# A change to a kernel

A Trainium2 kernel in raw Bass. Each change is traced through the code before it is run; then its result is given, and at the end why.

## The inputs

From the reference program:

~~~python
D_MODEL = 1024
BATCH = 1
SEQ = 256
DEPTH = 2
HG_HEADS = 4
HG_KDIM = 128
HG_VDIM = 128
HG_CHUNK = 64
ATT_GROUPS = ((128, 1), (512, 4), (2048, 16))
N_GROUPS = 3
ATT_HEADS = 4
ATT_DIM = 128
ROPE_THETA = 500000.0
ROPE_DIM = ATT_DIM // 4
D_FF = 4 * D_MODEL
EPS = 1e-6
HG_QK_W = HG_HEADS * HG_KDIM
HG_V_W = HG_HEADS * HG_VDIM
ATT_W = ATT_HEADS * ATT_DIM
ATT_QKV_W = 3 * N_GROUPS * ATT_W
SPLITS = (HG_QK_W, HG_QK_W, HG_V_W, HG_V_W, ATT_QKV_W, D_MODEL, D_MODEL)
N_IN = HG_QK_W + HG_QK_W + HG_V_W + HG_V_W + ATT_QKV_W + D_MODEL + D_MODEL
PLE_DIM = 256
HEAD_DIM = 64
DIFF_HEADS = 4
DIFF_QK = 2 * HEAD_DIM
DIFF_V = 2 * HEAD_DIM
FOX_HEADS = 4
FOX_DIM = HEAD_DIM
RET_HEADS = 4
RET_DIM = HEAD_DIM
WA = DIFF_HEADS * DIFF_V
WB = FOX_HEADS * FOX_DIM
WC = RET_HEADS * RET_DIM
MIX_WIDTH = WA + WB + WC
IN_SIZES = (DIFF_HEADS * DIFF_QK, DIFF_HEADS * DIFF_QK, WA, WB, WB, WB, FOX_HEADS, WC, WC, WC, WC)
IN_COLS = sum(IN_SIZES)
Q_BLOCK = 128
RET_CHUNK = 128
def setup_inputs(seed=0):
    out = dict(first_inputs(seed))
    for name, value in second_inputs(seed + 1).items():
        if name != "x":
            out[name + "_2"] = value
    return out
def setup_inputs(seed=0):
    import zlib
    import numpy as np
    out = dict(_drawn_inputs(seed))
    spreads = {}
    factors = {'ple_norm_2': 3.126, 'norm1_g': 3.14, 'hg_norm_g': 2.84, 'lambda_q2_2': 4.423}
    for name, (base, spread) in spreads.items():
        noise = np.random.default_rng([zlib.crc32(name.encode()), seed]).standard_normal(out[name].shape)
        drawn = base * np.exp(spread * noise) if base else spread * noise
        out[name] = __import__('jax').numpy.asarray(drawn.astype(out[name].dtype))
    for name, factor in factors.items():
        out[name] = (out[name] * factor).astype(out[name].dtype)
    return out
~~~

## The kernel

This version passes the check below. Parts that the changes do not touch are left out, as marked.

~~~python
import itertools
import numpy as np
import concourse.bass as bass
from concourse import mybir
from contextlib import ExitStack
F32 = mybir.dt.float32
F32R = mybir.dt.float32r
BF16 = mybir.dt.bfloat16
I8 = mybir.dt.int8
U32 = mybir.dt.uint32
ALU = mybir.AluOpType
ACT = mybir.ActivationFunctionType
AX = mybir.AxisListType
P = 128
T = 2
D = 1024
# ... lines 17 to 21 left out
FF2, FE, NE = 2816, 3584, 8
# ... lines 23 to 27 left out
    def at(self, *key):
        return self.sem, self.place[key]
    def inc(self, *key):
        assert self.keys[self.n] == key, (self.sem.name, self.keys[self.n], key)
        self.n += 1
        return self.sem, 1
# ... lines 34 to 38 left out
    def at(self, *key):
        return self.whole.at(self.name, *key)
    def inc(self, *key):
        return self.whole.inc(self.name, *key)
# ... lines 43 to 45 left out
    def inc(self):
        self.n += 1
        return self.sem, 1
    def now(self):
        return self.sem, self.n
class Lane:
    def __init__(self, pieces, split, late=False):
        self.pieces, self.split, self.late = pieces, split, late
        self.piece = self.cut = 0
# ... lines 55 to 68 left out
    def tick(self):
        for g in list(self.side):
            if next(g, "end") == "end":
                self.side.remove(g)
        self.rest()
# ... lines 74 to 79 left out
    def up(self, key, nk=2):
        for kp in range(nk):
            i = self.take((key, kp))
            for t in range(T):
                yield i, kp, t
                if t == 0 and self.fine:
                    self.tick()
            if kp < nk - 1:
                self.tick()
    def down(self, key, nk):
        for kp in range(nk):
            i = self.take((key, kp))
            yield i, kp
            self.tick()
    def soft(self, n, lc, beat, ready, score, turn, value):
        line, begun = [None] * (lc + 1), 0
        while begun < n or any(x is not None for x in line):
            done, turned = line[lc], line[lc - 1]
# ... lines 98 to 132 left out
def plan(dr):
# ... lines 134 to 136 left out
    def up(key, w, c0, n, K=D):
        for kp in range(K // 512):
            out.append(((key, kp), rows(w, kp, c0, n), 4, n))
    def down(key, w, r0, K):
        for kp in range(K // 256):
            out.append(((key, kp), w[r0 + kp * 256:r0 + kp * 256 + 256, :].rearrange("(k p) n -> p k n", p=P), 2, D))
    def mlp(key, gate, upw, dn, F):
        ng = -(-F // 512)
        for n in range(ng + 1):
            w = min(512, F - n * 512)
            if n < ng:
                if gate is not None:
                    up((key, "g", n), gate, n * 512, w)
                up((key, "u", n), upw, n * 512, w)
            if n:
                down((key, "d", n - 1), dn, (n - 1) * 512, min(512, F - (n - 1) * 512))
# ... lines 153 to 165 left out
        for kp in range(2):
# ... lines 167 to 186 left out
def program(nc, dr, cf, cb, ci, out):
    ctx = ExitStack()
    with ctx:
# ... lines 190 to 193 left out
        def sig(name, *keys):
            if len(keys) == 1 and isinstance(keys[0], list):
                return Sig(sem("s_" + name), keys[0])
            return Sig(sem("s_" + name), itertools.product(*[range(k) if isinstance(k, int) else k for k in keys]))
        PS = ctx.enter_context(nc.psum_tensor("PS", [P, 8, 512], F32))
# ... lines 199 to 201 left out
        XTH = sb("XTH", [P, 8, 256], F32R)
        XTL = sb("XTL", [P, 8, 256], F32R)
        HTH = sb("HTH", [P, 4, 256], F32R)
        HTL = sb("HTL", [P, 4, 256], F32R)
        RTH = sb("RTH", [P, 8, 8], F32R)
        RTL = sb("RTL", [P, 8, 8], F32R)
        X = sb("X", [P, T, D])
        XN = sb("XN", [P, T, D])
        AR = sb("AR", [P, 16384])
# ... lines 211 to 217 left out
        sm = sb("sm", [P, 256])
# ... lines 219 to 256 left out
        HM = ar(15360, 1024).rearrange("p (t n) -> p t n", t=2)
# ... lines 258 to 282 left out
        SGT = ar(2560, 2048).rearrange("p (t n) -> p t n", t=2)
# ... lines 284 to 302 left out
        G2 = ar(7168, 256).rearrange("p (t j) -> p t j", t=2)
        PC2 = ar(7424, 256).rearrange("p (t j) -> p t j", t=2)
        PT2 = ar(7680, 256)
        LB, OMB, lt = sm[:, 0:4], sm[:, 4:8], sm[:, 8:32]
# ... lines 307 to 312 stand in the diff
        for l in range(2):
            for key, ap, n in ((("n1", l), dr["norm1_g"], 8), (("n2", l), dr["norm2_g"], 8), (("nm", l), dr["norm_mix_2"], 8),
                               (("nf", l), dr["norm_ffn_2"], 8), (("pn", l), dr["ple_norm_2"], 8),
                               (("hb", l), dr["hg_lower_bounds"], 4), (("hn", l), dr["hg_norm_g"], 4),
                               (("sub", l), dr["diff_subln_2"], 1), (("rg", l), dr["ret_gn_2"], 2)):
                if key != ("n1", 0):
# ... lines 319 to 323 left out
        def gc(key, c=0, n=1):
            return G[:, rows[key][0] + c:rows[key][0] + c + n]
        PIECES = plan(dr)
        NP = len(PIECES)
        first, final = {}, {}
        for i, ((key, kp), _, _, _) in enumerate(PIECES):
# ... lines 330 to 337 left out
        wl = sig("wl", NP, 2)
        wdone = sig("wdone", NP)
        tops = {("m1", 0), ("m1", 1), ("m2", 0)}
        tdone = sig("tdone", [(i,) for key, i in sorted(final.items(), key=lambda x: x[1])
                              if key[0] != "moe" and (key[0] not in tops or key[1] != "d" or key[2] == (5 if key[0][0] == "m2" else 7))])
        def acc(key, t):
            return wdone.at(final[key]) if t else tdone.at(final[key])
# ... lines 345 to 360 left out
        rsd = sig("rsd", roots)
        mean = sig("mean", states[0] + states[1] + [("two", 1)] + tails[0] + tails[1])
        rs0 = sig("rs0", 1)
        xadd = sig("xadd", [(s, l, j, t) for s, l in (("o1", 0), ("m1", 0), ("o1", 1), ("m1", 1), ("o2", 0), ("m2", 0), ("pg", 0),
# ... lines 365 to 378 left out
        tasks = [(1, l, i) for l in range(2) for i in range(8)] + [(2, l, i) for l in range(2) for i in range(12)]
        att = [sig(x, tasks) for x in ("scored", "masked", "maxed", "exped", "turned", "copied", "valued")]
        (sc1, smk1, mx1, ex1, tr1a, pa1, pv1), (sc2, smk2, mx2, ex2, tr2, pa2, pv2) = ([x.part(b) for x in att] for b in (1, 2))
        tr1b, pd1 = (sig(x, [(l, i) for l in range(2) for i in range(4, 8)]) for x in ("tr1b", "pd1"))
# ... lines 383 to 391 stand in the diff
        e2 = sig("e2", 2, ("vf", "qkb", "qa", "ka", "va", "qkc", "vgc"), 2)
        H2X = ("qb", "kb", "qa", "ka", "qkc")
        hx2, q2h, q2v, rot2 = sig("hx2", 2, H2X, 2), sig("q2h", 2, H2X), sig("q2v", 2, H2X[:-1]), sig("rot2", 2, 2)
        rcp2, dp2 = sig("rcp2", 2, 12), sig("dp2", 2, range(4, 12))
# ... lines 396 to 431 left out
        def sync():
# ... lines 433 to 439 left out
            for cut in range(NP + 1):
# ... lines 441 to 443 left out
                if cut == moe_end + 1:
                    yield
                    i = 0
                    for e in range(NE):
                        for n in range(FE // 512):
                            cs = slice(n * 512, n * 512 + 512)
# ... lines 450 to 591 left out
        def tensor():
# ... lines 593 to 595 left out
            turned = [None] * 4
            def bank(b):
                if free[b] is not None:
                    pe.wait_ge(*free[b])
                    free[b] = None
# ... lines 601 to 604 left out
            def pair(o, lh, ll, c, a, b, k, start, stop, second=None, fresh=None):
                fresh = turned[c] if fresh is None else fresh
# ... lines 607 to 618 left out
                pe.wait_ge(*fresh[1])
# ... lines 620 to 630 left out
            def piece(i):
                _, _, nb, n = PIECES[i]
                return [f[:, i % WR, 0:nb * n].rearrange("p (k n) -> p k n", k=nb) for f in (WH, WL)]
            def blocks(w, c=slice(None)):
                return [w[:, k, c] for k in range(w.shape[1])]
            def group(key, n, nk=2, k0=0, banks=(4, 5)):
                for i, kp, t in lane.up(key, nk):
                    a, b = piece(i)
                    if t == 0:
                        pe.wait_ge(*wl.at(i, 0))
                    if kp == 0:
                        bank(banks[t])
                    for k in (0, 2):
                        if t == 0 and k == 2:
                            pe.wait_ge(*wl.at(i, 1))
                        m = pair(PS[:, banks[t], 0:n], *xt(t), (k0 + kp * 4 + k) // 2, blocks(a), blocks(b), k,
                                 kp == 0 and k == 0, kp == nk - 1 and k == 2)
                    if t == 1:
                        m.then_inc(*wdone.inc(i))
# ... lines 650 to 655 stand in the diff
                    pe.wait_ge(*wl.at(i, 0))
                    for j in range(2):
                        for t in range(T):
                            if begin and kp == 0:
                                bank(b0 + 2 * t + j)
                            js, ts = slice(j * 512, j * 512 + 512), slice(t * P, t * P + P)
                            m = pair(PS[:, b0 + 2 * t + j, :], lambda c: lh[:, c, ts], lambda c: ll[:, c, ts], kp, blocks(a, js),
                                     blocks(b, js), 0, begin and kp == 0, end and kp == nk - 1,
                                     wl.at(i, 1) if (j, t) == (0, 0) else None, fresh[kp] if fresh and (j, t) == (0, 0) else ())
                            if (j, t) == (1, 1):
                                m.then_inc(*wdone.inc(i))
                            elif (j, t) == (0, 1) and end and kp == nk - 1:
                                m.then_inc(*tdone.inc(i))
                            yield kp, j, t
            def half(key, src, h, ready, s0=None, nch=4, b0=6):
                s0 = 4 * h if s0 is None else s0
                for r in range(nch // 2):
                    if ready[r] is not None:
                        pe.wait_ge(*ready[r])
                    bank(b0 + r)
                    for c in range(2):
                        for t in range(T):
                            cc = s0 + 2 * r + c
                            m = pe.transpose(PS[:, b0 + r, c * 256 + t * P:c * 256 + t * P + P], src[:, t, cc * P:cc * P + P], ident)
                    m.then_inc(*tx.inc(*key, h, r))
                    free[b0 + r] = xl.at(*key, h, r)
                    if key[0] != "pt":
                        turned[2 * h + r] = xh.at(*key, h, r), xl.at(*key, h, r)
# ... lines 684 to 792 left out
            def mlp_turn(s, l, n):
                pe.wait_ge(*mu.at(s, l, n, 1))
                for r in range(1 if (s, n) == ("m2", 5) else 2):
                    bank(6 + r)
                    for c in range(2):
                        for t in range(T):
                            m = pe.transpose(PS[:, 6 + r, c * 256 + t * P:c * 256 + t * P + P],
                                             HM[:, t, (2 * r + c) * P:(2 * r + c) * P + P], ident)
# ... lines 801 to 830 stand in the diff
            pe.wait_ge(ld_i, 16)
            pe.wait_ge(ld_g0, 16)
            pe.transpose(PS[:, 7, 0:8], G0, ident[0:8, 0:8]).then_inc(*gt.inc(0))
            free[7] = gcol.at(0)
            half(("n1", 0), X, 0, ((ld_x, 16), None))
            for l in range(2):
# ... lines 837 to 868 left out
                for n in range(2):
                    for kp, t in group(("out1", l, n), 512):
                        if (n, kp, t) == (0, 0, 0):
                            half(("ny", l), XN, 1, (yy.at(l, 1, 1), None))
                        if (n, kp, t) == (1, 0, 1):
                            half(("n2", l), X, 0, (xadd.at("o1", l, 0, 1), None))
# ... lines 875 to 884 stand in the diff
                if dst_rot:
                    yield
                pe.wait_ge(*(rot2.at(l, 1) if dst_rot else e2.at(l, name, 1)))
                for b in range(2):
                    bank(6 + b)
# ... lines 890 to 921 left out
            def attend2(l):
# ... lines 923 to 926 left out
                def score(i):
                    kind, t, pr = place(i)
                    nk = (t + 1) * P
# ... lines 930 to 955 left out
                def value(i):
                    kind, t, pr = place(i)
# ... lines 958 to 1028 left out
            def experts():
# ... lines 1030 to 1171 left out
                down = [lane.take((("moe", "d", NE - 1, FE // 512 - 1), kp)) for kp in range(2)]
# ... lines 1173 to 1195 left out
            def fallback():
# ... lines 1197 to 1201 left out
                for e in range(NE):
# ... lines 1203 to 1217 left out
                    for n in range(FE // 512):
# ... lines 1219 to 1237 left out
                        for kp in range(2):
                            pe.wait_ge(ld_o[i % 2], 16 * (i // 2 + 1))
                            wb = WB[:, i % 2, :].rearrange("p (k n) -> p k n", k=2)
                            for j in range(2):
                                for k in range(2):
                                    m = pe.matmul(PS[:, 2 + j, :], HT2[:, 2 * kp + k, :], wb[:, k, j * 512:j * 512 + 512],
                                                  start=n == 0 and kp + k == 0, stop=n == FE // 512 - 1 and kp + k == 2,
                                                  skip_group_check=True)
# ... lines 1246 to 1255 left out
            for l in range(2):
# ... lines 1257 to 1300 left out
                for n in range(2):
# ... lines 1302 to 1304 left out
                    pe.wait_ge(*wl.at(i, 0))
                    for t in range(T):
                        bank(bk + t)
                        for k in (0, 2):
                            if (t, k) == (0, 2):
                                pe.wait_ge(*wl.at(i, 1))
# ... lines 1311 to 1313 left out
                    m.then_inc(*wdone.inc(i))
# ... lines 1315 to 1319 left out
                for n in range(2):
# ... lines 1321 to 1323 left out
                    pe.wait_ge(*wl.at(i, 0))
                    for t in range(T):
                        for k in (0, 2):
                            if (t, k) == (0, 2):
                                pe.wait_ge(*wl.at(i, 1))
                            m = pair(PS[:, bk + t, :], *xt(t), 2 + k // 2, blocks(a), blocks(b), k, False, k == 2)
                        if t == 0:
                            m.then_inc(*tdone.inc(i))
                        else:
                            m.then_inc(*wdone.inc(i))
                        if (n, t) == (1, 0):
                            half(("nf", l), X, 0, (xadd.at("o2", l, 0, 1), None))
# ... lines 1336 to 1342 stand in the diff
                half(("pn", 0), X, 0, (xadd.at("m2", 0, 0, 1), None))
                pe.wait_ge(*xl.at("pt", 0, 0, 0))
                for kp, j, t in group_down(("pp", 0), 1, PTH, PTL, True, True):
                    pass
                for n in range(2):
                    for kp, t in group(("pg", 0, n), 512):
# ... lines 1349 to 1360 left out
            for t in range(T):
                bank(t)
                for kp, i in enumerate(last):
                    a, b = piece(i)
                    if t == 0:
                        pe.wait_ge(*wl.at(i, 0))
                    for k in range(4):
                        kk = kp * 4 + k
                        if (t, k) == (0, 2):
                            pe.wait_ge(*wl.at(i, 1))
                        m = mm3(PS[:, t, :], XTH[:, kk, t * P:t * P + P], XTL[:, kk, t * P:t * P + P], a[:, k, :], b[:, k, :],
                                kk == 0, kk == 7)
                    if t:
                        m.then_inc(*wdone.inc(i))
                    elif kp:
                        m.then_inc(*tdone.inc(i))
        def scalar():
# ... lines 1378 to 1389 left out
            def half(key, h, gains, hi=XTH, nch=4, b0=6):
                for r in range(nch // 2):
                    d0, pv = 4 * h + 2 * r, PS[:, b0 + r, :].rearrange("p (c m) -> p c m", c=2)
                    act.wait_ge(*tx.at(*key, h, r))
                    if gains[2 * r] is None:
                        act.copy(hi[:, d0:d0 + 2, :], pv).then_inc(*xh.inc(*key, h, r))
                    else:
                        act.activation(hi[:, d0, :], pv[:, 0, :], ACT.Copy, scale=gains[2 * r])
                        act.activation(hi[:, d0 + 1, :], pv[:, 1, :], ACT.Copy, scale=gains[2 * r + 1]).then_inc(*xh.inc(*key, h, r))
            def gain4(key, h):
                return [gc(key, 4 * h + c) for c in range(4)]
            def norm(key, x0, x1):
                for t, x in enumerate((x0, x1)):
                    if x is not None:
                        act.wait_ge(*x)
                    m = act.activation(XN[:, t, :], X[:, t, :], ACT.Square, scale=D ** -0.5, accum_out=ss[:, t:t + 1])
                m.then_inc(*ssq.inc(*key))
# ... lines 1407 to 1437 left out
            def hgrn(l):
# ... lines 1439 to 1442 left out
                for t in range(T):
# ... lines 1444 to 1446 left out
                    act.activation(SG[:, 0:512], PS[:, 2 + t, :], ACT.Square, scale=P ** -0.5).then_inc(*hsq.inc(l, t))
                    yield
                lane.flags.add(("hgrn", l))
            def plain(l, g, o, fn):
                for t in range(T):
                    act.wait_ge(*acc(("in1", l, g), t))
                    act.activation(o[t], PS[:, 4 + t, :], fn, scale=rs[:, t:t + 1]).then_inc(*ev1.inc(l, g, t))
            def attend1(l):
                def score(i):
                    b, t, h, nk = i % 2, i // 4, i % 4, 3 * P * (i // 4 + 1)
                    act.wait_ge(*mx1.at(l, i))
                    act.activation(SC[:, b, 0:nk], SC[:, b, 0:nk], ACT.Exp, scale=-1.0, bias=sm[:, 48 + 4 * b:49 + 4 * b],
                                   accum_out=sm[:, 64 + 4 * t + h:65 + 4 * t + h]).then_inc(*ex1.inc(l, i))
                def turn(i):
                    n = 512 if i >= 4 else 384
                    act.wait_ge(*tr1a.at(l, i))
                    act.copy(PT[:, i % 2, 0:n], PS[:, 6, 0:n]).then_inc(*pa1.inc(l, i))
                return lane.soft(8, 1, True, lambda i: True, score, turn, lambda i: None)
            def mlp_turn(s, l, n):
# ... lines 1466 to 1500 stand in the diff
            def second_params():
                for _ in range(8):
                    yield
                act.wait_ge(*lama.at(0))
# ... lines 1505 to 1507 left out
                act.copy(RTH[:, :, :], RT[:, :].rearrange("p (c e) -> p c e", c=8)).then_inc(*rth.inc(0))
            for l in range(2):
                for g in range(17):
# ... lines 1511 to 1531 left out
                    else:
                        cs = slice((g - 13) % 2 * 512, (g - 13) % 2 * 512 + 512)
# ... lines 1534 to 1558 left out
                for n in range(2):
                    for i, kp, t in lane.up(("out1", l, n)):
                        if (n, kp, t) == (0, 0, 0):
                            half(("ny", l), 1, [None] * 4)
                        if (n, kp, t) == (1, 0, 1):
# ... lines 1564 to 1573 stand in the diff
                    act.wait_ge(*xadd.at("m1", 1, 1, 1))
                    act.activation(NJ[2 * t], X[:, t, :], ACT.Square, scale=D ** -0.5, accum_out=ss[:, t:t + 1])
                    m = act.activation(NJ[2 * t + 1], XN[:, t, :], ACT.Square, scale=D ** -0.5, accum_out=q2[:, t:t + 1])
                m.then_inc(*n2q.inc(0))
            def qk_task(l, name, to, rot=False):
                for t in range(T):
                    act.wait_ge(*acc(("in2", l, name), t))
                    act.mul(ZT2[:, t, :], PS[:, (2 if name == "qa" else 4) + t, :], rs[:, t:t + 1]).then_inc(*e2.inc(l, name, t))
# ... lines 1582 to 1592 left out
            def fox_gate(l):
                for t in range(T):
                    act.wait_ge(*acc(("in2", l, "vf"), t))
                    if t == 0:
                        act.wait_ge(*(rsd.at("nm", 1) if l else rs0.at(0)))
                    act.mul(VB[:, t, :], PS[:, 4 + t, 0:256], rs[:, t:t + 1]).then_inc(*e2.inc(l, "vf", t))
# ... lines 1599 to 1604 left out
            def qkb_task(l):
                for t in range(T):
                    act.wait_ge(*acc(("in2", l, "qkb"), t))
# ... lines 1608 to 1652 left out
            def retention(l):
# ... lines 1654 to 1657 left out
                act.activation(q3, MIX[:, :, 768:1024].rearrange("p t (h d) -> p t h d", h=4), ACT.Square,
                               scale=0.125).then_inc(*rsq.inc(l))
# ... lines 1660 to 1753 left out
            for l in range(2):
# ... lines 1755 to 1803 left out
                    half(("pt", 1), 0, [None] * 2, PTH, 2, b0=0)
                for n in range(2):
                    lane.take((("out2", l, n), 1))
                    if n == 1:
# ... lines 1808 to 1814 stand in the diff
                half(("pn", 0), 0, gain4(("pn", 0), 0))
                for _ in lane.down(("pp", 0), 1):
                    pass
                for n in range(2):
                    for i, kp, t in lane.up(("pg", 0, n)):
# ... lines 1820 to 1824 left out
                    for t in range(T):
                        act.wait_ge(*acc(("pg", 0, n), t))
                        if (n, t) == (0, 0):
                            act.wait_ge(*rsd.at("pn", 0))
                        act.activation(SGT[:, t, n * 512:n * 512 + 512], PS[:, 4 + t, :], ACT.Sigmoid,
                                       scale=rs[:, t:t + 1]).then_inc(*pgs.inc(0, n, t))
            def gate(n, t):
                act.wait_ge(*acc(("pg", 1, n), t))
                if (n, t) == (0, 0):
                    act.wait_ge(*rsd.at("pn", 1))
                act.activation(SGT[:, t, n * 512:n * 512 + 512], PS[:, (6, 0)[n] + t, :], ACT.Sigmoid,
                               scale=rs[:, t:t + 1]).then_inc(*pgs.inc(1, n, t))
            def squares(n, t):
                cs = slice(n * 512, n * 512 + 512)
                act.wait_ge(*xadd.at("pg", 1, n, t))
# ... lines 1840 to 1861 left out
        def vector():
# ... lines 1863 to 1871 left out
            def half(key, h, gains, hi=XTH, lo=XTL, nch=4, b0=6):
                for r in range(nch // 2):
                    d0, pv = 4 * h + 2 * r, PS[:, b0 + r, :].rearrange("p (c m) -> p c m", c=2)
                    dve.wait_ge(*xh.at(*key, h, r))
                    if gains[2 * r] is None:
                        m = dve.tensor_tensor(lo[:, d0:d0 + 2, :], pv, hi[:, d0:d0 + 2, :].bitcast(F32), ALU.subtract)
                    else:
                        for c in range(2):
                            m = dve.scalar_tensor_tensor(out=lo[:, d0 + c, :], in0=pv[:, c, :], scalar=gains[2 * r + c],
                                                         in1=hi[:, d0 + c, :].bitcast(F32), op0=ALU.mult, op1=ALU.subtract)
                    m.then_inc(*xl.inc(*key, h, r))
            def gain4(key, h):
                return [gc(key, 4 * h + c) for c in range(4)]
# ... lines 1885 to 1991 left out
            def attend1(l):
                def score(i):
# ... lines 1994 to 2007 left out
                    dve.tensor_reduce(mx, s2, AX.X, ALU.min).then_inc(*mx1.inc(l, i))
# ... lines 2009 to 2012 left out
                def value(i):
                    t, h = i // 4, i % 4
                    if h == 3:
# ... lines 2016 to 2018 left out
                        dve.wait_ge(*own.now())
# ... lines 2020 to 2024 left out
            def mlp_turn(s, l, n):
                for r in range(1 if (s, n) == ("m2", 5) else 2):
                    dve.wait_ge(*mth.at(s, l, n, r))
                    dve.tensor_tensor(HTL[:, 2 * r:2 * r + 2, :], PS[:, 6 + r, :].rearrange("p (c m) -> p c m", c=2),
                                      HTH[:, 2 * r:2 * r + 2, :].bitcast(F32), ALU.subtract).then_inc(*mtl.inc(s, l, n, r))
            def add_x(s, l, dkey, j):
                for t in range(T):
# ... lines 2032 to 2056 stand in the diff
                        lane.tick()
                    else:
                        mlp_turn(s, l, n - 1)
                    if n:
                        nk = min(512, F - (n - 1) * 512) // 256
# ... lines 2062 to 2069 stand in the diff
            half(("n1", 0), 0, gain4(("n1", 0), 0))
            def second_params():
                for _ in range(8):
                    yield
                dve.wait_ge(ld_m, N_LDM)
                for l in range(2):
                    for j in range(2):
                        dve.tensor_tensor(LQ[:, l, 2 * j, :], LQ[:, l, 2 * j, :], LQ[:, l, 2 * j + 1, :], ALU.mult).then_inc(*own.inc())
                        dve.wait_ge(*own.now())
# ... lines 2079 to 2087 left out
                dve.tensor_tensor(RTL[:, :, :], RT[:, :].rearrange("p (c e) -> p c e", c=8), RTH[:, :, :].bitcast(F32),
                                  ALU.subtract).then_inc(*rtl.inc(0))
            def times_gain(j):
                js = slice(j * 512, j * 512 + 512)
                for t in range(T):
                    if t == 0:
                        dve.wait_ge(*xadd.at("m1", 1, j, 1))
                    m = dve.tensor_tensor(XN[:, t, js], X[:, t, js], GB1[:, js], ALU.mult)
                m.then_inc(*tg.inc(j))
            def first_of_two():
# ... lines 2098 to 2113 left out
            for l in range(2):
# ... lines 2115 to 2141 left out
                for n in range(2):
                    for t in range(T):
# ... lines 2144 to 2146 left out
                        dve.wait_ge(*acc(("bra", l, n), t))
                        dve.tensor_tensor(o, PS[:, (4, 0)[n] + t, :], o, ALU.mult).then_inc(*bra.inc(l, n, t))
                for n in range(2):
                    for _ in lane.up(("brb", l, n), 1):
                        pass
                    for t in range(T):
# ... lines 2153 to 2155 left out
                        dve.wait_ge(*acc(("brb", l, n), t))
                        dve.tensor_tensor(z, PS[:, (2, 4)[n] + t, :], z, ALU.mult).then_inc(*own.inc())
                        dve.wait_ge(*own.now())
                        dve.tensor_tensor(o, o, z, ALU.add).then_inc(*yy.inc(l, n, t))
                half(("ny", l), 0, [None] * 4)
                for n in range(2):
                    for i, kp, t in lane.up(("out1", l, n)):
                        if (n, kp, t) == (0, 0, 0):
                            half(("ny", l), 1, [None] * 4)
                        if (n, kp, t) == (1, 0, 1):
                            half(("n2", l), 0, gain4(("n2", l), 0))
                    for t in range(T):
                        xo = X[:, t, n * 512:n * 512 + 512]
                        dve.wait_ge(*acc(("out1", l, n), t))
# ... lines 2170 to 2179 stand in the diff
                if rot:
                    yield
                else:
                    dve.wait_ge(*hx2.at(l, name, 1))
# ... lines 2184 to 2186 left out
            def fox_gate(l):
# ... lines 2188 to 2196 left out
                dve.wait_ge(*own.now())
# ... lines 2198 to 2200 left out
                dve.wait_ge(*own.now())
# ... lines 2202 to 2205 left out
                dve.tensor_tensor(y, x, z, ALU.subtract).then_inc(*lf.inc(l))
# ... lines 2207 to 2234 left out
            def attend2(l):
# ... lines 2236 to 2239 left out
                def score(i):
                    kind, t, _ = place(i)
                    b, nk = i % 4, (t + 1) * P
# ... lines 2243 to 2257 left out
                def turn(i):
                    kind, _, _ = place(i)
# ... lines 2260 to 2268 left out
                def value(i):
                    kind, t, pr = place(i)
# ... lines 2271 to 2332 left out
            def experts():
# ... lines 2334 to 2339 left out
                mx, f8, oh, o1 = (te(sm[:, o:o + 16]) for o in (152, 168, 184, 228))
# ... lines 2341 to 2482 left out
                for j in range(2):
                    for t in range(T):
                        xo = X[:, t, j * 512:j * 512 + 512]
# ... lines 2486 to 2490 left out
            def fallback():
                dve.wait_ge(*wl.at(moe_end - 1, 1))
                for e in range(NE):
# ... lines 2494 to 2510 left out
                    for t in range(T):
                        for j in range(2):
                            xo = X[:, t, j * 512:j * 512 + 512]
# ... lines 2514 to 2516 left out
            for l in range(2):
# ... lines 2518 to 2562 left out
                for n in range(2):
                    lane.take((("out2", l, n), 1))
                    for t in range(T):
                        if (n, t) == (1, 0):
                            half(("nf", l), 0, gain4(("nf", l), 0))
                        xo = X[:, t, n * 512:n * 512 + 512]
                        dve.wait_ge(*acc(("out2", l, n), t))
# ... lines 2570 to 2576 stand in the diff
                half(("pn", 0), 0, gain4(("pn", 0), 0))
                for _ in lane.down(("pp", 0), 1):
                    pass
                for n in range(2):
                    for i, kp, t in lane.up(("pg", 0, n)):
# ... lines 2582 to 2585 left out
                    for t in range(T):
                        sg, xo = SGT[:, t, n * 512:n * 512 + 512], X[:, t, n * 512:n * 512 + 512]
                        if t == 0:
                            dve.wait_ge(*acc(("pp", 0), n))
# ... lines 2590 to 2592 left out
                        dve.tensor_tensor(xo, xo, sg, ALU.add).then_inc(*xadd.inc("pg", 0, n, t))
            def add_gated(n, t):
                cs = slice(n * 512, n * 512 + 512)
                sg, xo = SGT[:, t, cs], X[:, t, cs]
# ... lines 2597 to 2601 left out
                dve.tensor_tensor(xo, xo, sg, ALU.add).then_inc(*xadd.inc("pg", 1, n, t))
                if (n, t) == (0, 0):
                    dve.wait_ge(ld_f2, 16)
                dve.wait_ge(*xadd.at("pg", 1, n, t))
# ... lines 2606 to 2679 left out
def kernel(**inputs):
# ... lines 2681 to 2688 left out
    cs = []
    for name, a in zip(("cf", "cb", "ci"), constants()):
        arrays[f"const_{name}"] = a
        cs.append(nc.dram_tensor(f"const_{name}", a.shape, mybir.dt.from_np(a.dtype), kind="ExternalInput").ap())
# ... lines 2693 to 2696 left out
~~~

## The check

Each version is built for the chip and then run in the instruction-level simulator with its race detector on. The run must end, and the outputs must be finite and agree with the reference within bounds. A version can fail by a data race, a semaphore race, a deadlock, NaN or inf, wrong values, a read of memory that it has not written, or a refusal by the build. The simulator fills memory that was never written with NaN and refuses most reads of bytes that still belong to an earlier tile.

## Change 1, to the kernel above

~~~diff
--- before.py
+++ after.py
@@ -307,6 +307,7 @@
         ss, rs, r4 = sm[:, 32:34], sm[:, 34:36], sm[:, 40:44]
         NLAM, lp, LF = sm[:, 80:82], sm[:, 84:88], sm[:, 88:136]
         r8 = sm[:, 200:208].rearrange("p (t h) -> p t h", t=2)
+        rr = sm[:, 250:252]
         q2, r2, r1 = sm[:, 208:210], sm[:, 210:212], sm[:, 212:214]
         s4 = sm[:, 216:220].rearrange("p (t n) -> p t n", t=2)
         rows, gains_in = {}, []
@@ -383,9 +384,9 @@
         oad = sig("oad", 2, 2)
         zsa, zsb, bra, yy = sig("zsa", 2), sig("zsb", 2), sig("bra", 2, 2, 2), sig("yy", 2, 2, 2)
         MLP = [("m1", 0, n) for n in range(8)] + [("m1", 1, n) for n in range(8)] + [("m2", 0, n) for n in range(6)]
+        MLPR = [k + (r,) for k in MLP for r in range(1 if k == ("m2", 0, 5) else 2)]
         mr, mu = sig("mr", [k + (t,) for k in MLP for t in range(T)]), sig("mu", [k + (t,) for k in MLP for t in range(T)])
-        MLPR = [k + (r,) for k in MLP for r in range(1 if k == ("m2", 0, 5) else 2)]
-        mt, mth, mtl = sig("mt", MLPR), sig("mth", MLPR), sig("mtl", MLPR)
+        mt, mth, mtl = sig("mt", [k for k in MLPR if k[0] == "m2"]), sig("mth", MLPR), sig("mtl", MLPR)
         tg, n2q = sig("tg", 2), sig("n2q", 1)
         par_a, par_v = sig("par_a", [("lame", 0), ("rth", 0)]), sig("par_v", [("lama", 0), ("lamd", 0), ("rtl", 0)])
         (lame, rth), (lama, lamd, rtl) = (par_a.part(x) for x in ("lame", "rth")), (par_v.part(x) for x in ("lama", "lamd", "rtl"))
@@ -650,6 +651,42 @@
                     elif kp == nk - 1:
                         m.then_inc(*tdone.inc(i))
                     yield kp, t
+            def group_turned(key):
+                for i, kp, t in lane.up(key):
+                    a, b = (blocks(w) for w in piece(i))
+                    o = [PS[:, 4 + t, s * 256:s * 256 + 256] for s in range(2)]
+                    cs = [slice((2 * t + s) * P, (2 * t + s) * P + P) for s in range(2)]
+                    if t == 0:
+                        pe.wait_ge(*wl.at(i, 0))
+                    if kp == 0:
+                        bank(4 + t)
+                    for k in (0, 2):
+                        if t == 0 and k == 2:
+                            pe.wait_ge(*wl.at(i, 1))
+                        c, start, stop = (kp * 4 + k) // 2, kp == 0 and k == 0, kp == 1 and k == 2
+                        fresh = turned[c]
+                        if fresh is not None:
+                            pe.wait_ge(*fresh[0])
+                        for s in range(2):
+                            for d in range(2):
+                                h = XTH[:, 2 * c + d, :]
+                                pe.matmul(o[s], a[k + d][:, cs[s]], h, start=start and s + d == 0, stop=False, skip_group_check=True)
+                                if fresh is None:
+                                    m = pe.matmul(o[s], a[k + d][:, cs[s]], XTL[:, 2 * c + d, :], start=False, stop=False,
+                                                  skip_group_check=True)
+                                m = pe.matmul(o[s], b[k + d][:, cs[s]], h, start=False, stop=stop and d == 1, skip_group_check=True)
+                        if fresh is not None:
+                            pe.wait_ge(*fresh[1])
+                            turned[c] = None
+                            for s in range(2):
+                                for d in range(2):
+                                    m = pe.matmul(o[s], a[k + d][:, cs[s]], XTL[:, 2 * c + d, :], start=False, stop=stop and d == 1,
+                                                  skip_group_check=True)
+                    if t == 1:
+                        m.then_inc(*wdone.inc(i))
+                    elif kp == 1:
+                        m.then_inc(*tdone.inc(i))
+                    yield kp, t
             def group_down(key, nk, lh, ll, begin, end, b0=0, fresh=None):
                 for i, kp in lane.down(key, nk):
                     a, b = piece(i)
@@ -801,30 +838,45 @@
                     m.then_inc(*mt.inc(s, l, n, r))
                     free[6 + r] = mtl.at(s, l, n, r)
                 return [(mth.at(s, l, n, r), mtl.at(s, l, n, r)) for r in range(1 if (s, n) == ("m2", 5) else 2)]
-            def mlp(s, l, F, norm, start):
+            def mlp1(l, start):
+                s, ng = "m1", 8
+                key = (s, l)
+                for n in range(ng + 1):
+                    if n < ng:
+                        for kp, t in group_turned((key, "u", n)):
+                            if (n, kp, t) == (0, 0, 0):
+                                half(("n2", l), X, 1, (xadd.at("o1", l, 1, 1), None))
+                        free[4], free[5] = (mu.at(s, l, n, t) for t in range(T))
+                        lane.tick()
+                    if n:
+                        ht = [(mth.at(s, l, n - 1, r), mtl.at(s, l, n - 1, r)) for r in range(2)]
+                        for kp, j, t in group_down((key, "d", n - 1), 2, HTH, HTL, n == 1, n == ng, 0, ht):
+                            if n == ng and (kp, j, t) == (1, 1, 0):
+                                start()
+                for t in range(T):
+                    for j in range(2):
+                        free[2 * t + j] = xadd.at(s, l, j, t)
+            def mlp(s, l, F, norm):
                 key, ng = (s, l), -(-F // 512)
                 for n in range(ng + 1):
                     if n < ng:
-                        kind = "u" if s == "m1" else "g"
-                        for kp, t in group((key, kind, n), min(512, F - n * 512)):
+                        for kp, t in group((key, "g", n), min(512, F - n * 512)):
                             if (n, kp, t) == (0, 0, 0):
                                 half(norm, X, 1, (xadd.at("o" + s[1], l, 1, 1), None))
                             if n and (kp, t) == (0, 1):
                                 ht = mlp_turn(s, l, n - 1)
-                        free[4], free[5] = ((mu if s == "m1" else mr).at(s, l, n, t) for t in range(T))
-                        if s == "m2":
-                            lane.tick()
-                            for kp, t in group((key, "u", n), min(512, F - n * 512)):
-                                pass
-                            free[4], free[5] = (mu.at(s, l, n, t) for t in range(T))
+                        free[4], free[5] = (mr.at(s, l, n, t) for t in range(T))
+                        lane.tick()
+                        for kp, t in group((key, "u", n), min(512, F - n * 512)):
+                            pass
+                        free[4], free[5] = (mu.at(s, l, n, t) for t in range(T))
                         lane.tick()
                     else:
                         ht = mlp_turn(s, l, n - 1)
                     if n:
                         nk = min(512, F - (n - 1) * 512) // 256
                         for kp, j, t in group_down((key, "d", n - 1), nk, HTH, HTL, n == 1, n == ng, 0, ht):
-                            if n == ng and (kp, j, t) == (nk - 1, 1, 0) and start is not None:
-                                start()
+                            pass
                 for t in range(T):
                     for j in range(2):
                         free[2 * t + j] = xadd.at(s, l, j, t)
@@ -875,10 +927,10 @@
                     free[4], free[5] = xadd.at("o1", l, n, 0), xadd.at("o1", l, n, 1)
                     lane.tick()
                 if l == 0:
-                    mlp("m1", l, 4096, ("n2", l), lambda: half(("n1", 1), X, 0, (xadd.at("m1", 0, 0, 1), None)))
+                    mlp1(l, lambda: half(("n1", 1), X, 0, (xadd.at("m1", 0, 0, 1), None)))
                 else:
                     lane.side.append(iter(range(9)))
-                    mlp("m1", l, 4096, ("n2", l), lambda: half(("nm", 0), XN, 0, (tg.at(0), None)))
+                    mlp1(l, lambda: half(("nm", 0), XN, 0, (tg.at(0), None)))
             def qk_task(l, name, dst_rot):
                 yield
                 yield
@@ -1336,7 +1388,7 @@
                         free[bk + t] = xadd.at("o2", l, n, t)
                 if l == 0:
                     lane.side.append(ple_turn())
-                    mlp("m2", 0, FF2, ("nf", 0), None)
+                    mlp("m2", 0, FF2, ("nf", 0))
                 else:
                     yield from experts()
                     continue
@@ -1466,35 +1518,63 @@
                 for r in range(1 if (s, n) == ("m2", 5) else 2):
                     act.wait_ge(*mt.at(s, l, n, r))
                     act.copy(HTH[:, 2 * r:2 * r + 2, :], PS[:, 6 + r, :].rearrange("p (c m) -> p c m", c=2)).then_inc(*mth.inc(s, l, n, r))
-            def mlp(s, l, F, nkey, start):
+            def high(l, n, r):
+                if n:
+                    act.wait_ge(*wdone.at(first[(("m1", l), "d", n - 1)] + r))
+                act.wait_ge(*mu.at("m1", l, n, r))
+                act.copy(HTH[:, 2 * r:2 * r + 2, :], HM[:, r, :].rearrange("p (c m) -> p c m", c=2)).then_inc(*mth.inc("m1", l, n, r))
+            def mlp1(l, start):
+                nkey, key, ng = ("n2", l), ("m1", l), 8
+                for n in range(ng + 1):
+                    if n < ng:
+                        for i, kp, t in lane.up((key, "u", n)):
+                            if (n, kp, t) == (0, 0, 0):
+                                half(nkey, 1, gain4(nkey, 1))
+                                norm(nkey, xadd.at("o1", l, 1, 1), None)
+                            if n and (kp, t) == (0, 0):
+                                if n == 1:
+                                    high(l, 0, 0)
+                                high(l, n - 1, 1)
+                        for t in range(T):
+                            act.wait_ge(*acc((key, "u", n), t))
+                            if n:
+                                act.wait_ge(*mtl.at("m1", l, n - 1, t))
+                            act.activation(HM[:, t, :], PS[:, 4 + t, :], ACT.Relu).then_inc(*mr.inc("m1", l, n, t))
+                        lane.tick()
+                    if n:
+                        for i, kp in lane.down((key, "d", n - 1), 2):
+                            if n < ng and kp == 1:
+                                high(l, n, 0)
+                            if n == ng and kp == 0:
+                                high(l, n - 1, 1)
+                            if n == ng and kp == 1:
+                                start()
+            def mlp(s, l, F, nkey):
                 key, ng = (s, l), -(-F // 512)
                 for n in range(ng + 1):
                     w = min(512, F - n * 512)
                     if n < ng:
-                        kind, fn = ("u", ACT.Relu) if s == "m1" else ("g", ACT.Silu)
-                        for i, kp, t in lane.up((key, kind, n)):
+                        for i, kp, t in lane.up((key, "g", n)):
                             if (n, kp, t) == (0, 0, 0):
                                 half(nkey, 1, gain4(nkey, 1))
                                 norm(nkey, xadd.at("o" + s[1], l, 1, 1), None)
                             if n and (kp, t) == (0, 1):
                                 mlp_turn(s, l, n - 1)
                         for t in range(T):
-                            act.wait_ge(*acc((key, kind, n), t))
+                            act.wait_ge(*acc((key, "g", n), t))
                             if (n, t) == (0, 0):
                                 act.wait_ge(*rsd.at(*nkey))
-                            act.activation(HM[:, t, 0:w], PS[:, 4 + t, 0:w], fn, scale=rs[:, t:t + 1]).then_inc(*mr.inc(s, l, n, t))
-                        if s == "m2":
-                            lane.tick()
-                            for i, kp, t in lane.up((key, "u", n)):
-                                pass
+                            act.activation(HM[:, t, 0:w], PS[:, 4 + t, 0:w], ACT.Silu, scale=rs[:, t:t + 1]).then_inc(*mr.inc(s, l, n, t))
+                        lane.tick()
+                        for i, kp, t in lane.up((key, "u", n)):
+                            pass
                         lane.tick()
                     else:
                         mlp_turn(s, l, n - 1)
                     if n:
                         nk = min(512, F - (n - 1) * 512) // 256
                         for i, kp in lane.down((key, "d", n - 1), nk):
-                            if n == ng and kp == nk - 1 and start is not None:
-                                start()
+                            pass
             act.dma_start(G0, dr["norm1_g"][0].rearrange("(c p) -> c p", p=P)).then_inc(ld_g0, 16)
             act.wait_ge(*gcol.at(0))
             half(("n1", 0), 0, gain4(("n1", 0), 0))
@@ -1564,10 +1644,10 @@
                             half(("n2", l), 0, gain4(("n2", l), 0))
                     lane.tick()
                 if l == 0:
-                    mlp("m1", l, 4096, ("n2", l), lambda: half(("n1", 1), 0, gain4(("n1", 1), 0)))
+                    mlp1(l, lambda: half(("n1", 1), 0, gain4(("n1", 1), 0)))
                 else:
                     lane.side.append(second_params())
-                    mlp("m1", l, 4096, ("n2", l), lambda: half(("nm", 0), 0, gain4(("nm", 0), 0)))
+                    mlp1(l, lambda: half(("nm", 0), 0, gain4(("nm", 0), 0)))
             def two_norms():
                 half(("nm", 0), 1, gain4(("nm", 0), 1))
                 for t in range(T):
@@ -1808,7 +1888,7 @@
                         half(("nf", l), 0, gain4(("nf", l), 0))
                 if l == 0:
                     lane.side.append(ple_turn())
-                    mlp("m2", 0, FF2, ("nf", 0), None)
+                    mlp("m2", 0, FF2, ("nf", 0))
                 else:
                     yield from experts()
                     continue
@@ -2032,25 +2112,61 @@
                     xo = X[:, t, j * 512:j * 512 + 512]
                     if t == 0:
                         dve.wait_ge(*acc(dkey, j))
-                    dve.tensor_tensor(xo, PS[:, 2 * t + j, :], xo, ALU.add).then_inc(*xadd.inc(s, l, j, t))
-            def mlp(s, l, F, nkey, start):
+                    if s == "m1":
+                        dve.scalar_tensor_tensor(out=xo, in0=PS[:, 2 * t + j, :], scalar=rr[:, t:t + 1], in1=xo, op0=ALU.mult,
+                                                 op1=ALU.add).then_inc(*xadd.inc(s, l, j, t))
+                    else:
+                        dve.tensor_tensor(xo, PS[:, 2 * t + j, :], xo, ALU.add).then_inc(*xadd.inc(s, l, j, t))
+            def low(l, n, r):
+                dve.wait_ge(*mth.at("m1", l, n, r))
+                dve.tensor_tensor(HTL[:, 2 * r:2 * r + 2, :], HM[:, r, :].rearrange("p (c m) -> p c m", c=2),
+                                  HTH[:, 2 * r:2 * r + 2, :].bitcast(F32), ALU.subtract).then_inc(*mtl.inc("m1", l, n, r))
+            def mlp1(l, start):
+                nkey, key, ng = ("n2", l), ("m1", l), 8
+                for n in range(ng + 1):
+                    if n < ng:
+                        for i, kp, t in lane.up((key, "u", n)):
+                            if (n, kp, t) == (0, 0, 0):
+                                half(nkey, 1, gain4(nkey, 1))
+                            if n and (kp, t) == (0, 0):
+                                if n == 1:
+                                    low(l, 0, 0)
+                                low(l, n - 1, 1)
+                        for t in range(T):
+                            dve.wait_ge(*mr.at("m1", l, n, t))
+                            dve.tensor_tensor(HM[:, t, :], PS[:, 4 + t, :], HM[:, t, :], ALU.mult).then_inc(*mu.inc("m1", l, n, t))
+                        if n == 1:
+                            dve.wait_ge(*rsd.at(*nkey))
+                            dve.tensor_tensor(rr, rs, rs, ALU.mult).then_inc(*own.inc())
+                            squared = own.now()
+                        lane.tick()
+                    if n:
+                        for i, kp in lane.down((key, "d", n - 1), 2):
+                            if n < ng and kp == 1:
+                                low(l, n, 0)
+                            if n == ng and kp == 0:
+                                low(l, n - 1, 1)
+                            if n == ng and kp == 1:
+                                dve.wait_ge(*squared)
+                                add_x("m1", l, (key, "d", n - 1), 0)
+                                start()
+                add_x("m1", l, (key, "d", ng - 1), 1)
+            def mlp(s, l, F, nkey):
                 key, ng = (s, l), -(-F // 512)
                 for n in range(ng + 1):
                     w = min(512, F - n * 512)
                     if n < ng:
-                        for i, kp, t in lane.up((key, "u" if s == "m1" else "g", n)):
+                        for i, kp, t in lane.up((key, "g", n)):
                             if (n, kp, t) == (0, 0, 0):
                                 half(nkey, 1, gain4(nkey, 1))
                             if n and (kp, t) == (0, 1):
                                 mlp_turn(s, l, n - 1)
-                        if s == "m2":
-                            lane.tick()
-                            for i, kp, t in lane.up((key, "u", n)):
-                                pass
+                        lane.tick()
+                        for i, kp, t in lane.up((key, "u", n)):
+                            pass
                         for t in range(T):
                             hm_ = HM[:, t, 0:w]
-                            if s == "m2":
-                                dve.wait_ge(*acc((key, "u", n), t))
+                            dve.wait_ge(*acc((key, "u", n), t))
                             dve.wait_ge(*mr.at(s, l, n, t))
                             dve.scalar_tensor_tensor(out=hm_, in0=PS[:, 4 + t, 0:w], scalar=rs[:, t:t + 1], in1=hm_, op0=ALU.mult,
                                                      op1=ALU.mult).then_inc(*mu.inc(s, l, n, t))
@@ -2062,8 +2178,6 @@
                         for i, kp in lane.down((key, "d", n - 1), nk):
                             if n == ng and kp == nk - 1:
                                 add_x(s, l, (key, "d", n - 1), 0)
-                                if start is not None:
-                                    start()
                 add_x(s, l, (key, "d", ng - 1), 1)
             dve.wait_ge(*gt.at(0))
             dve.tensor_copy(G[:, NG:NG + 8], PS[:, 7, 0:8]).then_inc(*gcol.inc(0))
@@ -2170,10 +2284,10 @@
                         dve.tensor_tensor(xo, PS[:, 4 + t, :], xo, ALU.add).then_inc(*xadd.inc("o1", l, n, t))
                     lane.tick()
                 if l == 0:
-                    mlp("m1", l, 4096, ("n2", l), lambda: half(("n1", 1), 0, gain4(("n1", 1), 0)))
+                    mlp1(l, lambda: half(("n1", 1), 0, gain4(("n1", 1), 0)))
                 else:
                     lane.side.append(second_params())
-                    mlp("m1", l, 4096, ("n2", l), first_of_two)
+                    mlp1(l, first_of_two)
             def qk_task(l, name, to, rot=False):
                 yield
                 yield
@@ -2570,7 +2684,7 @@
                         dve.tensor_tensor(xo, PS[:, (4, 2)[n] + t, :], xo, ALU.add).then_inc(*xadd.inc("o2", l, n, t))
                 if l == 0:
                     lane.side.append(ple_turn())
-                    mlp("m2", 0, FF2, ("nf", 0), None)
+                    mlp("m2", 0, FF2, ("nf", 0))
                 else:
                     yield from experts()
                     continue
~~~

### Trace

1. Hunks in order:
- `rr = sm[:, 250:252]`: new two-column scratch.
- `mt` is cut to m2 keys; `mth`, `mtl` keep `MLPR`, now defined earlier.
- PE `group_turned`: up projection with weights stationary and XTH/XTL moving, into banks 4 and 5.
- PE `mlp1` for m1, without transposes; `mlp` becomes m2 only. Call sites follow.
- ACT `high` and `mlp1`: HM to HTH copies, Relu without `rs`; `mlp` m2 only.
- DVE: `add_x` scales by `rr` for m1; `low` and `mlp1`; `mlp` m2 only. Call sites follow.

2. Algebra. Before, `rs*u` was used twice: `relu(rs*u)*(rs*u)` equals `rs^2 * relu(u)*u`, since rs is positive. The new code makes `relu(u)*u`, and `add_x` multiplies by `rr[:, t:t + 1]`. Down outputs `PS[:, 2t+j, :]` have tokens of tile t on partitions, so a per-partition scalar is the right axis. XTH already carries the gains through `gain4`. The values agree.

3. Layout. In `group_turned` the output is lhsT.T @ rhs with lhsT `a[k + d][:, cs[s]]` [128,128] and rhs `XTH[:, 2c+d, :]` [128,256], giving [128,256] at `PS[:, 4+t, s*256:...]`. Feature chunk is 2t+s. `HM[:, r, :]` as `(c m)` goes to `HTH[:, 2r+c, :]`, so HTH chunk 2r+c holds the same chunk. Down piece kp holds rows `kp*256 + k*128 + p`, chunk 2kp+k, and `group_down` passes `c = kp` to `pair`. Consistent.

4. Does the single start flag serve two regions in one bank? `start=start and s + d == 0` marks only s=0, d=0 at kp=0, k=0. The Trainium skill's page on PSUM says first_mm clears the written-bits of the whole bank on the written quadrants, and a later matmul without it overwrites where bits are clear. So s=1's first matmul overwrites and s=0's sum survives. A second start in the bank would have been fatal; there is none. Output is 512 columns per bank. At (0, kp=1, t=0), c=3 is fresh, so the b matmul sets stop before the XTL matmuls; the same page says last_mm has no effect, and the calls carry `skip_group_check=True`.

5. Are the weight halves loaded when read? `wl.at(i, 0)` is awaited at t==0 and `wl.at(i, 1)` only at k==2, while b is read at k=0. In the passing code `group` calls `pair(..., blocks(a), blocks(b), k, ...)` under the same two waits, and `group_down` with two blocks passes `wl.at(i, 1)` as `second`. Thus index 0 or 1 selects the half of the blocks, high and low together. The final `mm3` loop reads both a and b at k=0,1 under index 0 as well. The new reads stay within this.

6. XT freshness. `turned[0]`, `turned[1]` come from `half(("n2", l), X, 0, ...)` in out1; at n=0, kp=0, t=0, c=0 and 1 wait fresh[0] before XTH and fresh[1] before XTL. `half(("n2", l), X, 1, ...)` runs at yield (0,0,0), setting `turned[2]`, `turned[3]` before kp=1. At t=1 fresh is None, already waited for on the same queue. Closed.

7. Counters on PE. wdone increments at t==1 on the last m, tdone at kp==1, t==0. Keys of kind "u" are in `tdone`, since only kind "d" is filtered for tops. In the fresh branch m is the last XTL matmul. `acc(u, 0)` is the tdone of bank 4, `acc(u, 1)` the wdone of bank 5. Good.

8. Order of mth/mtl. `MLPR` wants (n,0),(n,1). ACT: n=1 at (0,0): high(0,0), high(0,1). down0 kp=1: high(1,0). up2 at (0,0): high(1,1). Middle: down3 kp=1 high(4,0), up5 high(4,1). Last: down6 kp=1 high(7,0); n=8, kp=0: high(7,1). DVE `low` stands at the same places. The `inc` assertions hold. `mt` is incremented only in m2's `mlp_turn`, in order.

9. Is HTH overwritten while PE reads it? high(n,r) waits `wdone.at(first[(("m1", l), "d", n - 1)] + r)`: piece r of down n-1 is the last reader of chunks 2r,2r+1. For n=0, l=1, mu("m1",1,0,r) lies behind up0 of layer 1, later in PE program order than layer 0's down 7, and the TensorE page says matmuls complete in program order. HTL follows `mth`, so inherits this.

10. HM. ACT Relu n≥1 waits `mtl(n-1, t)`, so low's read of HM[t] is done, and high's read came before mth. DVE reads PS after `mr`, which follows acc, so ACT and DVE never share a bank. PE reuses banks 4 and 5 behind `mu`. DVE's own read-after-write on HM in `low` passes through mu, ACT, mth. All ordered.

11. Could a new wait cycle form? PE runs up0, up1, down0, up2, down1. ACT at down(n-1) kp=1 waits wdone of down(n-1) kp=0, which needs mth(n-1,0) and mtl(n-1,0), issued by up n at the latest. At n=8, high(7,1) waits down6 kp=1, needing mth(6,1), issued in up7. DVE waits in `low` only on highs in the matching slot. PE's `start` waits for xadd(m1,0,0,1), which DVE issues after tdone of (j,t)=(0,1), yielded before (1,1,0). Tick counts per n are as in the old m1 path on all three engines, so `second_params` meets its peers at the same ticks. The weight-splitting lines are left out, but every earlier piece has its operands issued by then.

12. `rr`. DVE waits `rsd.at(*nkey)` at n==1 and squares. In the old code ACT waited for the same value before mr(0,0), and DVE waited for mr(0,0) before n=1, so rsd was always producible by then; the wait at n==1 cannot be earlier than that. The scalar read follows `dve.wait_ge(*squared)`, which meets the Vector page's warning on a stale same-engine [P,1] operand. add_x for j=1 follows too. `start` for l=1 may alter rs, but rr is a copy.

13. The removed ACT wait on rsd: later rewrites of ss follow xadd from DVE, issued after DVE's rsd wait. No ordering is lost. Columns 250:252 fit in sm's 256; printed users end at 244 (`te` at 228+16). Other sm slices are left out, so an overlap cannot be excluded or shown.

14. Operand legality. STT reads one PSUM input, X and rr in SBUF from partition 0. `low` reads two SBUF inputs, both starting at partition 0. HTH is F32R written by ACT, as before. Banks 6 and 7 keep `free` from `half`, with no m1 transposes to set it. Legal.

15. Forecast: no fault found. The riskiest access is the overwrite of HTH by `high` while down n-1 runs, closed by the wdone wait at `first[...] + r`; the shared bank is closed by the single start. The remaining doubt is the unseen use of sm 250:252 and the unseen lane code. A pass is expected.

Verdict before the run: it passes the check (chance of passing: 85 in 100).

### Result

The version passed the check. It also gave the right result on a Trainium2 chip.

## Why change 1 passed

A near version failed with a data race:

~~~text
RaceCondition: Single-core race (core 0)
WRITE(AR) without proper synchronization with prior op READ(AR) which is DVE instruction #273, but this WRITE is only synchronized with DVE instructions through #270.
Prior Instruction I-11892 : DVE TensorTensor wait:S[s_mth]>=1 out=[dt.float32r@HTL_set:[[1024, 128], [1, 512]]] in=[dt.float32@AR_set+15360:[[16384, 128], [1, 512]], dt.float32@HTH_set:[[1024, 128], [1, 512]]] op=AluOpType.subtract  update:S[s_mtl]++1
Current Instruction I-9902 : ACT Activation wait:S[s_tdone]>=25 out=[dt.float32@AR_set+15360:[[16384, 128], [1, 512]]] in=[dt.float32@PS_set+2048:[[4096, 128], [1, 512]], 0, 1, 0] func=ActivationFunctionType.Relu  update:S[s_mr]++1
~~~

From that version to this one:

~~~diff
--- before.py
+++ after.py
@@ -1538,4 +1538,6 @@
                         for t in range(T):
                             act.wait_ge(*acc((key, "u", n), t))
+                            if n:
+                                act.wait_ge(*mtl.at("m1", l, n - 1, t))
                             act.activation(HM[:, t, :], PS[:, 4 + t, :], ACT.Relu).then_inc(*mr.inc("m1", l, n, t))
                         lane.tick()
~~~

The easiest break was reuse of HM. In `mlp1`, DVE's `low` reads `HM[:, r, :]` to form HTL, and on the next trip ACT's Relu overwrites `HM[:, t, :]`. Nothing else printed orders the pair. `high` makes ACT wait for `mu`, which precedes `low`; the Relu's own `acc((key, "u", n), t)` is incremented by PE's up projection n, which comes before down n-1, where PE waits for `mtl` of n-1, and `group_turned` does not wait for `mtl`. The line `act.wait_ge(*mtl.at("m1", l, n - 1, t))`, under `if n:`, holds the Relu until `low` for that half has finished.

The near version lacks just those two lines. Its message fits n = 1, t = 0 of layer 0. The prior op waits `s_mth` ≥ 1, reads `AR_set+15360` (the first half of HM) and increments `s_mtl`: `low(0, 0, 0)`. The current op is the Relu from `PS_set+2048`, which is 4 × 512 and so bank 4, into the same bytes. It waited only for `s_tdone`, and was ordered with DVE only through #270, short of #273.

The deciding rule, from the message, is that an overwrite must be ordered after an earlier read on another engine. The architecture page agrees that engines run in parallel and are ordered only by semaphores. The changed version's pass on a chip is given; no chip run of the near version is shown.

The trace in hindsight. The forecast was right. Step 10 decided it: "ACT Relu n≥1 waits `mtl(n-1, t)`" is the very line that the near version lacks. Step 15 ranked the HTH overwrite first instead; no run shown tests the absence of that wait. Step 5 inferred the meaning of the `wl` halves, step 11 rested on left-out lane code, and step 13 left columns 250:252 of `sm` open. The pass shows no fault from any of the three for this version in the simulator, and the stated chip result agrees on the values.

To carry over. When a change makes a second engine read a scratch buffer after the product was formed in it, check that the next trip's overwrite waits for that last read; a wait on the producer or on the matmul that feeds the overwrite does not cover it unless the engine waited on made that read, or waited for it, before its increment.
